# A change to a kernel

A Trainium2 kernel in raw Bass. Each change is traced through the code before it is run; then its result is given, and at the end why.

## The inputs

From the reference program:

~~~python
D_MODEL = 1024
BATCH = 1
SEQ = 1024
DEPTH = 1
DEC_BATCH = 8
DEC_SEQ = 1
PAST_LEN = 8192
PAGE_SIZE = 128
MIX_WIDTH = D_MODEL
HEAD_DIM = 64
ATTN_WIDTH = MIX_WIDTH // 2
N_HEADS = ATTN_WIDTH // HEAD_DIM
KV_HEADS = 2
REP = N_HEADS // KV_HEADS
WINDOW = 128
ATTN_BLOCK = WINDOW
ATTN_SCALE = HEAD_DIM ** -0.5
ROPE_THETA = 10000.0
SSM_WIDTH = MIX_WIDTH - ATTN_WIDTH
SSM_HEAD_DIM = 64
SSM_HEADS = SSM_WIDTH // SSM_HEAD_DIM
SSM_GROUPS = 2
HEADS_PER_GROUP = SSM_HEADS // SSM_GROUPS
SSM_STATE = 128
CONV_K = 4
CONV_DIM = SSM_WIDTH + 2 * SSM_GROUPS * SSM_STATE
SSD_CHUNK = 128
N_EGROUPS = 4
EXP_PER_GROUP = 8
N_EXPERTS = N_EGROUPS * EXP_PER_GROUP
TOP_K = 2
EXPERT_FF = D_MODEL // 8
EPS = 1e-6
Q_END = N_HEADS * HEAD_DIM
K_END = Q_END + KV_HEADS * HEAD_DIM
V_END = K_END + KV_HEADS * HEAD_DIM
Z_END = V_END + SSM_WIDTH
XBC_END = Z_END + CONV_DIM
IN_DIM = XBC_END + SSM_HEADS
kernel_name = "hymba_swa_sink_ssd_hiermoe_step"
~~~

The reference program's inputs, by name, type and shape:

~~~text
x_prompt: float32 [1, 1024, 1024]
x_sample: float32 [8, 1, 1024]
cache_win_k: float32 [1, 8, 128, 2, 64]
cache_win_v: float32 [1, 8, 128, 2, 64]
state_conv: float32 [1, 8, 3, 1024]
state_ssm: float32 [1, 8, 8, 64, 128]
norm1: float32 [1, 1024]
w_in: float32 [1, 1024, 2312]
q_norm: float32 [1, 64]
k_norm: float32 [1, 64]
sinks: float32 [1, 8]
conv_w: float32 [1, 4, 1024]
conv_b: float32 [1, 1024]
dt_bias: float32 [1, 8]
a_log: float32 [1, 8]
d_skip: float32 [1, 8]
ssm_norm: float32 [1, 512]
w_out: float32 [1, 1024, 1024]
norm2: float32 [1, 1024]
w_grp: float32 [1, 1024, 4]
b_grp: float32 [1, 4]
w_exp: float32 [1, 1024, 32]
b_exp: float32 [1, 32]
w_gate: float32 [1, 32, 1024, 128]
w_up: float32 [1, 32, 1024, 128]
w_down: float32 [1, 32, 128, 1024]
~~~

## The kernel

This version passes the check below. Parts that the changes do not touch are left out, as marked.

~~~python
from contextlib import ExitStack
import numpy as np
import concourse.bass as bass
from concourse import mybir
from concourse.alu_op_type import AluOpType as ALU
F32 = mybir.dt.float32
BF16 = mybir.dt.bfloat16
I32 = mybir.dt.int32
U32 = mybir.dt.uint32
ACT = mybir.ActivationFunctionType
AX = mybir.AxisListType
P = 128
D = 1024
KC = D // P
SEQ = 1024
TILES = SEQ // P
DEC = 8
TOKENS = SEQ + DEC
# ... lines 19 to 23 left out
SH, SG, SP_, SN = 8, 2, 64, 128
CK = 4
CD = SH * SP_ + 2 * SG * SN
CC = CD // P
# ... lines 28 to 33 left out
NG, EPG = 4, 8
NE = NG * EPG
# ... lines 36 to 39 left out
ROWS = P - DEC
OVER_TILES = 2 * SEQ // (ROWS + 1)
SLOT_TILES = NE + OVER_TILES
EMPTY = 8192
RING = 4
CREDIT = 2
C_ID, C_TRI, C_STRICT, C_ONES, C_BAND, C_IOTA, C_CHOICE = 0, 128, 256, 384, 512, 768, 768 + NE
C_SLOT = C_CHOICE + 2 * (TILES + 1)
C_RANK = C_SLOT + 1
C_DEAL = C_SLOT + 3
C_END = C_DEAL + P
# ... lines 51 to 72 left out
def shape_constants():
# ... lines 74 to 79 left out
    c[:, C_BAND:C_BAND + P] = np.where(q > r, 0.0, -BIG)
    c[:, C_BAND + P:C_BAND + 2 * P] = np.where(q <= r, 0.0, -BIG)
# ... lines 82 to 89 stand in the diff
    c[:, C_DEAL + ROWS:C_DEAL + P] = 2 * SEQ + np.arange(DEC)
    return c
# ... lines 92 to 96 left out
    return np.concatenate([np.cos(ang), np.sin(ang)], axis=1).astype(np.float32)
def layer_kernel(nc, I, O):
    with ExitStack() as ctx:
        def sb(name, shape, dt=F32):
            return ctx.enter_context(nc.sbuf_tensor(name, shape, dt))
# ... lines 102 to 108 stand in the diff
        cum_dram = nc.dram_tensor("cum_dram", (P, SH), F32, kind="Internal").ap()
        mix_dram = nc.dram_tensor("mix_dram", (TILES, P, D), F32, kind="Internal").ap()
        con = sb("con", [P, C_END])
        ident, tri, strict, ones = (con[:, c:c + P] for c in (C_ID, C_TRI, C_STRICT, C_ONES))
# ... lines 113 to 115 left out
        w_route = sb("w_route", [P, KC, NG + NE])
# ... lines 117 to 122 left out
        norm2 = sb("norm2_sb", [P, D])
# ... lines 124 to 128 left out
        cum_rows = sb("cum_rows", [P, D])
        tT = sb("tT", [P, KC, P])
        xT = [tT, sb("xT1", [P, KC, P])]
# ... lines 132 to 134 left out
        rstd = sb("rstd", [P, 16])
# ... lines 136 to 140 left out
        kT = sb("kT", [P, 2, P])
# ... lines 142 to 146 left out
        mix_back = [sb(f"mix_back{u}", [P, KC, P]) for u in range(2)]
# ... lines 148 to 151 left out
        cv = sb("cv", [P, CC, P])
# ... lines 153 to 157 left out
        xd = sb("xd", [P, SH, SP_])
# ... lines 159 to 176 left out
        both = sb("both", [P, NE])
        counted = sb("counted", [P, NE])
# ... lines 179 to 189 left out
        flat_raw = raw[:, :, :].rearrange("p c n -> p (c n)")
        st_conv = flat_raw[0:DEC * (CK - 1), 0:CD]
        st_raw = cum_rows[0:DEC, :]
        st_acc = sb("st_acc", [P, CC, DEC])
        st_tmp = sb("st_tmp", [P, CC, DEC])
# ... lines 195 to 213 left out
        PAIRS = 2 * (TILES + 1)
        slot_tab = sb("slot_tab", [P, SLOT_TILES], I32)
        gate_tab = sb("gate_tab", [P, SLOT_TILES])
        EARLY = 2 * TILES
        etile_i = sb("etile_i", [1, OVER_TILES], I32)
        over_i = sb("over_i", [1, 1], I32)
# ... lines 220 to 226 stand in the diff
                   for half in (flat_s[:, D:2 * D], flat_xc, flat_raw[:, 0:2 * P])]
        over_sel = [half[:, :].rearrange("p (i r) -> p i r", r=P)
                    for half in (flat_pT[:, 0:THIRD * P], flat_pT[:, THIRD * P:2 * THIRD * P], flat_xc[:, 0:THIRD * P])]
        flat_onehot = onehot[:, :, :, :].rearrange("p a b e -> p (a b) e")
        flat_gate = gate[:, :, :].rearrange("p a b -> p (a b)")
# ... lines 232 to 234 left out
        nt = flat_xd[:, 0:4 * NE].rearrange("p (a e) -> p a e", a=4)
        ecmp = flat_cv[0:1, 0:OVER_TILES * NE].rearrange("p (j e) -> p j e", e=NE)
        etile = flat_cv[0:1, OVER_TILES * NE:OVER_TILES * (NE + 1)]
        def arena(at, n):
# ... lines 239 to 250 stand in the diff
        late_wgu = [flat_pT[:, 0:2 * D].rearrange("p (a k f) -> p a k f", a=2, k=KC), arena(15 * D, 2 * D).rearrange("p (a k f) -> p a k f", a=2, k=KC)]
        late_wd = [t[:, :], arena(17 * D, D)]
        idx_in = [sb(f"idx_in{w}", [P, 1], I32) for w in range(RING)]
# ... lines 254 to 257 left out
        S = {}
        for name in ("ssq xs xm xT tapa tapc projq projk projz proja projc qe qkv vc rawa dtp dl dta z rawc cumm cum ecd qsq qs qkr qkt qkc "
                     "se smax pexp prob ptm pta ptb pv at convd xcs xtm xtk xdt xde xd rmin rexpd cbm md ydm yf "
# ... lines 261 to 270 stand in the diff
            V[name] = sem("o_" + name)
        x_in = [sem(f"x_in{u}") for u in range(2)]
# ... lines 273 to 275 left out
        t_out = sem("t_out")
# ... lines 277 to 282 left out
        e_x = [sem(f"e_x{w}") for w in range(4)]
# ... lines 284 to 286 left out
        first_in, con_in, w_q, w_kv, w_z, late_in = (sem(name) for name in ("first_in", "con_in", "w_q", "w_kv", "w_z", "late_in"))
        w_x = [sem(f"w_x{half}") for half in range(2)]
        outs = sem("outs")
        block = ctx.enter_context(nc.Block())
        def now(eng, names, tile):
            for name in names.split():
                eng.wait_ge(S[name], tile + (CREDIT + 1))
# ... lines 294 to 302 stand in the diff
            return (1, 7)[c] if i == 0 else (4, 3)[c]
        def back(i):
            return x[(ORDER[i] + 1) % 2] if ORDER[i] < TILES else st_raw
        def back_landed(tile):
            return 32 * (tile // 2 + 1)
        def credit(eng, names):
            for name in names.split():
                eng.sem_inc(S[name], CREDIT)
# ... lines 311 to 315 left out
        def _(sp):
# ... lines 317 to 475 left out
            sp.wait_ge(T["ch"], DEC)
            load_first(3)
            sp.wait_ge(T["ssmT"], 2)
            sp.dma_start(O["ssm_prompt"].rearrange("a b (c l) p n -> (a b l p) c n", l=2), st_turned).then_inc(outs, 16)
            load_next_back(7)
# ... lines 481 to 487 stand in the diff
            for u in range(2):
                sp.wait_ge(e_x[u], 16)
            load_down(expert(RING - 2, EPG - 1), late_wd[0]).then_inc(e_w_late, 16)
            with sp.Fori(1, NE // RING - 1) as group:
                for w in range(RING):
                    sp.wait_ge(first_in, 32)
                    sp.wait_ge(E_["dn"], RING * group + (w - RING + 2))
# ... lines 495 to 502 left out
            over = sp.value_load(over_i[0:1, 0:1], min_val=0, max_val=OVER_TILES)
# ... lines 504 to 566 left out
        def act_square(act, i):
# ... lines 568 to 573 stand in the diff
            act.activation(tT[:, 0:4, :], bank[5][:, :].rearrange("p (k n) -> p k n", k=4), ACT.Copy).then_inc(S["tt"], 1)
        def act_store_h(act, i):
            tile, n, h = ORDER[i], width(ORDER[i]), back(i)
            now(act, "hres", i)
            act.dma_start(y_prompt[tile * P:tile * P + n, :] if tile < TILES else y_sample, h[0:n, :]).then_inc(h_out[tile % 2] if tile < TILES else late_in, 16)
        def act_residual(act, i):
            act_store_h(act, i)
            act_square(act, i)
        def act_store_t(act, i):
            tile, n = ORDER[i], width(ORDER[i])
            now(act, "td", i)
            act.dma_start(t_dram[tile * P:tile * P + n, :], t[0:n, :]).then_inc(t_out, 16)
        def act_turned_t(act, tile, n):
            now(act, "ttm", tile)
            last(act, "lgm", tile)
            act.activation(tT[:, 0:4, 0:n], bank[5][:, 0:4 * n].rearrange("p (k n) -> p k n", k=4), ACT.Copy)
            act.activation(tT[:, 4:8, 0:n], bank[6][:, 0:4 * n].rearrange("p (k n) -> p k n", k=4), ACT.Copy).then_inc(S["tt"], 1)
# ... lines 591 to 594 left out
        def act_router(act, tile, n):
            now(act, "sel", tile)
            act.activation(rexp[0:n, :], lg[0:n, 0:NG], ACT.Exp, bias=rt[0:n, 0:1], accum_out=rt[0:n, 1:2])
            act.activation(rt[0:n, 3:4], e8[0:n, 1:2], ACT.Exp, bias=rt[0:n, 2:3]).then_inc(S["gex"], 1)
        @block.scalar
        def _(act):
# ... lines 601 to 682 left out
            act.activation(keysT[:, 0:4, :].rearrange("p a b -> p (a b)"), bank[0][:, :], ACT.Copy).then_inc(T["kT"], 1)
            act_turned_t(act, 0, P)
            act.wait_ge(T["cv"], 1)
            act.activation(st_xc[:, :, :], st_acc[:, :, :], ACT.Silu).then_inc(T["cv"], 1)
# ... lines 687 to 691 left out
            act_router(act, 1, P)
# ... lines 693 to 699 stand in the diff
            act_residual(act, 3)
            act_store_t(act, 3)
# ... lines 702 to 712 left out
            act_router(act, 4, P)
# ... lines 714 to 739 stand in the diff
                act.activation(sil[u], bank[4 + u][:, 0:P], ACT.Silu).then_inc(E_["sil"], 1)
                if more:
                    act_turned(j + 1, (w + 1) % RING)
                act.wait_ge(E_["dn"], j + 2)
                act.wait_ge(E_["idx"], j + 2)
                if stored is not None:
                    act.wait_ge(e_out[w], stored)
                    act.wait_ge(E_["dec"], j - RING + 1)
                act.activation(yo[w][:, 0:512], bank[6][:, :], ACT.Copy, scale=gate_col[w][:, 0:1]).then_inc(E_["ya"], 1)
# ... lines 749 to 757 left out
            act.wait_ge(T["et"], 1)
            over = act.value_load(over_i[0:1, 0:1], min_val=0, max_val=OVER_TILES)
            with act.If(over > 0):
                act.wait_ge(e_out[0], 16 * NE // RING)
# ... lines 762 to 769 stand in the diff
                    act.activation(yo[0][:, 0:512], bank[6][:, :], ACT.Copy, scale=gate_col[0][:, 0:1])
                    act.activation(yo[0][:, 512:D], bank[7][:, :], ACT.Copy, scale=gate_col[0][:, 0:1]).then_inc(V["ye"], 1)
# ... lines 772 to 818 left out
        def dve_residual(dve, i, c):
            n, h = width(ORDER[i]), back(i)[0:width(ORDER[i]), 512 * c:512 * c + 512]
            now(dve, ("woa", "wob")[c], i)
            if c == 0 and n == P:
                dve.wait_ge(back_in[ORDER[i] % 2], back_landed(ORDER[i]))
            if c == 0 and n == DEC:
                dve.wait_ge(late_in, 48)
            if n == P:
                ins = dve.tensor_tensor(h, h, bank[out_bank(i, c)][:, :], ALU.add)
            else:
                for q in range(2):
                    piece = h[:, 256 * q:256 * q + 256]
                    ins = dve.tensor_tensor(piece, piece, bank[0][64 * c + 32 * q:64 * c + 32 * q + n, 0:256], ALU.add)
            ins.then_inc(S[("hra", "hres")[c]], 1)
# ... lines 833 to 841 stand in the diff
            last(dve, "lgm", i)
            dve.tensor_copy(tT[:, 4:8, :], bank[6][:, :].rearrange("p (k n) -> p k n", k=4)).then_inc(T["lastT"], 1)
        def dve_router(dve, tile, n, slot):
# ... lines 845 to 872 left out
            for k in range(2):
                dve.tensor_scalar(slot("onehot", n)[:, k], con[0:n, C_IOTA:C_IOTA + NE], fi[0:n, 2 + k:3 + k], None, ALU.is_equal)
# ... lines 875 to 881 stand in the diff
            dve.tensor_scalar(rt[0:n, 4:5], rt[0:n, 3:4], 1.0, None, ALU.add)
            dve.drain()
            dve.tensor_tensor(rt[0:n, 4:5], rt[0:n, 4:5], rt[0:n, 1:2], ALU.mult)
            dve.drain()
            dve.reciprocal(slot("gate", n)[:, 0:1], rt[0:n, 4:5])
# ... lines 887 to 893 stand in the diff
            dve.tensor_tensor(counted[0:n, :], counted[0:n, :], both[0:n, :], ALU.add)
        @block.vector
        def _(dve):
# ... lines 897 to 913 left out
            dve.tensor_tensor(xT[0][:, :, :], x_chan[0][:, :, :], bank[7][:, 2 * P:3 * P].unsqueeze(1).to_broadcast([P, KC, P]), ALU.mult).then_inc(S["xT"], 1)
# ... lines 915 to 943 left out
                now(dve, "xT", tile)
# ... lines 945 to 1032 left out
            def slot_of(i):
                return lambda name, n: routed[name][0:n, ORDER[i]]
# ... lines 1035 to 1061 left out
                dve.tensor_copy(keysT[:, 4:8, :].rearrange("p a b -> p (a b)"), bank[1][:, :]).then_inc(T["kT"], 1)
            def dve_scores_top():
# ... lines 1064 to 1071 left out
                dve.drain().then_inc(T["att"], 1)
            def dve_head_scales():
                dve.wait_ge(T["scT"], 1)
                dve.tensor_copy(st_sc[:, :, :], bank[2][:, 0:4 * (2 * DEC + 1)].rearrange("p (c n) -> p c n", c=4))
                dve.tensor_copy(st_zT[:, :, :], bank[2][:, 128:128 + 4 * DEC].rearrange("p (c n) -> p c n", c=4)).then_inc(T["scT"], 1)
# ... lines 1077 to 1083 stand in the diff
            def dve_attention():
                dve.wait_ge(T["att"], 3)
# ... lines 1086 to 1090 left out
                dve.drain().then_inc(T["att"], 1)
            def dve_values(pairs, rhs):
                n = pairs.stop - pairs.start
                dve.drain()
                for a, value in enumerate((con[:, C_CHOICE + pairs.start:C_CHOICE + pairs.stop], flat_gate[:, pairs])):
                    dve.tensor_tensor(rhs[:, :, a, :], flat_onehot[:, pairs, :], value.unsqueeze(2).to_broadcast([P, n, NE]), ALU.mult)
            def dve_select(pairs, sel):
                n = pairs.stop - pairs.start
                dve.drain()
                dve.tensor_tensor(sel, con[:, C_DEAL:C_DEAL + P].unsqueeze(1).to_broadcast([P, n, P]),
                                  flat_rank[:, pairs].unsqueeze(2).to_broadcast([P, n, P]), ALU.is_equal).then_inc(T["part"], 1)
            def dve_choices(pairs, sel, rhs):
                dve_values(pairs, rhs)
                dve_select(pairs, sel)
# ... lines 1105 to 1113 left out
                    dve.tensor_reduce(st_y[:, :, b - 1], st_ch[(b - 1) % 2], AX.X, ALU.add).then_inc(T["hst"], 1)
# ... lines 1115 to 1136 left out
                dve.tensor_tensor(gT[:, :, 0:DEC], st_y[:, :, :], ssm_norm[:, :].unsqueeze(2).to_broadcast([P, 4, DEC]), ALU.mult).then_inc(T["norm"], 1)
            def dve_probs_turned():
                dve.wait_ge(T["att"], 5)
                dve.tensor_copy(ps_T[:, :, :].rearrange("p b h -> p (b h)"), bank[0][:, 0:DEC * NH]).then_inc(T["att"], 1)
# ... lines 1141 to 1149 left out
                dve.tensor_copy(st_turned, bank[0][:, :].rearrange("p (c n) -> p c n", c=4)).then_inc(T["ssmT"], 1)
            def dve_ranked(i):
                n = width(ORDER[i])
                dve_gates(dve, i, n, slot_of(i))
                if n == P:
                    dve_rank(dve, i, n, slot_of(i))
            def dve_routed(i):
                dve_router(dve, i, width(ORDER[i]), slot_of(i))
# ... lines 1158 to 1206 left out
            dve_residual(dve, 5, 1)
            dve_ranked(4)
# ... lines 1209 to 1268 stand in the diff
                dve.tensor_tensor(decoded[DEC_AT:P, :], decoded[DEC_AT:P, :], yo[w][DEC_AT:P, :], ALU.add).then_inc(E_["dec"], 1)
            def dve_expert(j, w, stored, more=True):
                u = w % 2
                dve.wait_ge(E_["sil"], j + 1)
                dve.tensor_tensor(hidT[u], sil[u], bank[4 + u][:, P:2 * P], ALU.mult).then_inc(E_["hid"], 1)
# ... lines 1274 to 1277 left out
                dve.wait_ge(E_["dn"], j + 2)
                dve.wait_ge(E_["idx"], j + 2)
                if stored is not None:
# ... lines 1281 to 1289 stand in the diff
            for w in range(RING):
                j = NE - RING + w
                dve_expert(j, w, 16 * (j // RING), w < RING - 1)
            dve_decoded(NE - 1, RING - 1)
            over = dve.value_load(over_i[0:1, 0:1], min_val=0, max_val=OVER_TILES)
# ... lines 1295 to 1321 left out
                dve.tensor_copy(gate_tab[:, NE:NE + OVER_TILES], bank[1][:, OVER_TILES:2 * OVER_TILES]).then_inc(T["over"], 1)
                with dve.Fori(0, OVER_TILES) as j:
                    dve.wait_ge(V["sil"], j + 1)
                    dve.tensor_tensor(hidT[0], sil[0], bank[4][:, P:2 * P], ALU.mult).then_inc(V["hid"], 1)
# ... lines 1326 to 1330 left out
        def _(pool):
# ... lines 1332 to 1347 left out
                pool.tensor_tensor(xT[u][:, :, 0:n], x_chan[u][:, :, 0:n], rstd_row[:, 0:n].unsqueeze(1).to_broadcast([P, KC, n]), ALU.mult).then_inc(S["xT"], 1)
# ... lines 1349 to 1354 left out
                last(pool, "td", tile)
# ... lines 1356 to 1368 left out
                pool.tensor_tensor(xd[:, :, :], xtok[:, :, :], d_skip[:, :].unsqueeze(2).to_broadcast([P, SH, SP_]), ALU.mult).then_inc(S["xd"], 1)
# ... lines 1370 to 1403 left out
                pool.tensor_tensor(st_r[:, :, :].rearrange("p a b -> p (a b)"), st_n[:, :, :].rearrange("p a b -> p (a b)"), neg_half[:, 0:SG * DEC], ALU.pow).then_inc(T["norm"], 1)
# ... lines 1405 to 1410 left out
            def fetch_index(idx, j):
                return pool.tensor_copy(idx[:, :], slot_tab[:, bass.ds(j, 1)])
            def fetch_out(w, j):
                fetch_index(idx_out[w], j)
# ... lines 1415 to 1421 stand in the diff
            def pool_expert(group, w, left=NE):
                j = RING * group + w
                pool.wait_ge(E_["idx"], j + 2)
                if left > RING:
# ... lines 1426 to 1432 stand in the diff
                pool.wait_ge(E_["yd"], j + 2)
                if left > 1:
                    ins = fetch_out((w + 1) % RING, expert(w + 1, group))
                if left > RING + 1:
                    ins = fetch_index(idx_in[(w + 1) % RING], expert(w + 1, group + 1))
# ... lines 1438 to 1458 stand in the diff
            with pool.Fori(1, NE // RING - 2) as group:
                for w in range(RING):
# ... lines 1461 to 1463 left out
            pool.wait_ge(T["et"], 1)
            over = pool.value_load(over_i[0:1, 0:1], min_val=0, max_val=OVER_TILES)
            with pool.If(over > 0):
                pool.wait_ge(T["over"], 5)
# ... lines 1468 to 1471 left out
                    pool.sem_inc(E_["free"], 1)
# ... lines 1473 to 1477 left out
                    pool.sem_inc(E_["free"], 1)
# ... lines 1479 to 1482 left out
        def pe_turn_x(pe, src, ids, n, banks, done):
            for k in range(KC):
                cols = src.rearrange("t (p k) -> t k p", k=KC)[:, k, :]
                ins = pe.transpose(bank[banks[k // 4]][:, (k % 4) * n:(k % 4 + 1) * n], cols, ids)
            ins.then_inc(done, 1)
        def project(pe, u, out, n, cols, landed=()):
# ... lines 1489 to 1496 left out
            now(pe, "xT", tile)
# ... lines 1498 to 1506 left out
        def pe_q(pe, tile, u, n, landed=()):
# ... lines 1508 to 1511 left out
            now(pe, "xT", tile)
            project(pe, u, bank[0][0:n, :], n, slice(0, Q_END), landed).then_inc(S["projq"], 1)
        def pe_kv(pe, tile, u, n, landed=()):
# ... lines 1515 to 1518 left out
        def pe_xbc(pe, tile, u, n, half, chunks=(0, 1, 2, 3)):
# ... lines 1520 to 1529 left out
        def pe_z(pe, tile, u, n, landed=()):
# ... lines 1531 to 1534 left out
        def pe_out(pe, tile, c, ks=range(KC)):
            i = ORDER.index(tile)
            for k in ks:
                if k == 0:
                    if c == 0:
                        pe.wait_ge(back_in[tile % 2], back_landed(tile))
                    if tile > 1:
                        now(pe, ("hra", "hres")[c], ORDER.index(tile - 1))
                ins = pe.matmul(bank[out_bank(i, c)][:, :], mix_back[tile % 2][:, k, :], w_out[:, k, 512 * c:512 * c + 512], start=k == 0, stop=k == KC - 1)
                if k == KC - 1:
                    ins.then_inc(S[("woa", "wob")[c]], 1)
        def pe_out_decode(pe, k):
            if k == 0:
                pe.wait_ge(T["att"], 8)
                pe.wait_ge(T["ssmT"], 2)
            if k == REP:
                pe.wait_ge(T["norm"], 5)
            for c in range(4):
                ins = pe.matmul(bank[0][32 * c:32 * c + DEC, 0:256], mix[:, k, 0:DEC], w_out[:, k, 256 * c:256 * c + 256], start=k == 0, stop=k == KC - 1)
                if k == KC - 1 and c % 2 == 1:
                    ins.then_inc(S[("woa", "wob")[c // 2]], 1)
        def pe_turn_t(pe, tile, n):
            now(pe, "hres", tile)
            last(pe, "tt", tile)
# ... lines 1559 to 1570 stand in the diff
        def _(pe):
            pe.sem_inc(scored, 4)
# ... lines 1573 to 1718 left out
            def pe_final_state():
# ... lines 1720 to 1723 left out
                ins.then_inc(T["ssmT"], 1)
            def pe_state_mean():
                pe.wait_ge(T["norm"], 1)
                pe.matmul(bank[2][:, 0:4 * DEC], ones, st_g2[:, :, :].rearrange("p a b -> p (a b)"), start=True, stop=True).then_inc(T["norm"], 1)
            def pe_choices(some, sel, rhs, start=True, stop=True):
                for i in some:
                    lhs, at = sel(i)
                    cols = rhs(i)
                    ins = pe.matmul(bank[1][:, 0:cols.shape[1]], lhs[:, at, :], cols, start=start and i == some[0], stop=stop and i == some[-1])
# ... lines 1733 to 1739 stand in the diff
            def pe_turned(i):
                pe_turn_t(pe, i, width(ORDER[i]))
            def pe_routed(i):
                pe_router(pe, i, width(ORDER[i]))
            def pe_ranked(i):
                pe_rank(pe, i, width(ORDER[i]))
# ... lines 1746 to 1783 left out
            pe_state_mean()
# ... lines 1785 to 1825 stand in the diff
                    for k in range(KC):
                        ins = pe.matmul(out[:, a * P:(a + 1) * P], gu[:, a, k, :], xgT[w % 2][:, k, :], start=k == 0, stop=k == KC - 1)
                ins.then_inc(done, 1)
            def expert_down(w, done, down=None):
                down = wd[w] if down is None else down
                for c in range(2):
                    ins = pe.matmul(bank[6 + c][:, :], hidT[w % 2], down[:, 512 * c:512 * c + 512], start=True, stop=True)
# ... lines 1833 to 1840 stand in the diff
                    pe.wait_ge(e_w[w], 48 * group + 48)
# ... lines 1842 to 1847 stand in the diff
                pe.wait_ge(E_["ya"], j + 1)
                pe.wait_ge(E_["yd"], j + 1)
# ... lines 1850 to 1861 stand in the diff
                pe_choices(range(PAIRS), lambda i: (over_sel[i // THIRD], i % THIRD), lambda i: pair_prod[:, i, 0:2 * OVER_TILES]).then_inc(T["over"], 1)
                pe.wait_ge(T["over"], 5)
                pe.wait_ge(E_["ya"], NE + 1)
# ... lines 1865 to 1871 stand in the diff
                    pe.wait_ge(V["hid"], j + 1)
                    pe.wait_ge(V["ye"], j + 1)
# ... lines 1874 to 1882 left out
    arrays, ins, outs = {}, {}, {}
# ... lines 1884 to 1890 left out
        ins[name] = nc.dram_tensor(f"in_{name}", a.shape, mybir.dt.from_np(a.dtype), kind="ExternalInput").ap()
# ... lines 1892 to 1897 left out
    return tuple(got[name] for name, _ in OUTS)
~~~

## The check

Each version is built for the chip and then run in the instruction-level simulator with its race detector on. The run must end, and the outputs must be finite and agree with the reference within bounds. A version can fail by a data race, a semaphore race, a deadlock, NaN or inf, wrong values, a read of memory that it has not written, or a refusal by the build. The simulator fills memory that was never written with NaN and refuses most reads of bytes that still belong to an earlier tile.

## Change 1, to the kernel above

~~~diff
--- before.py
+++ after.py
@@ -82,8 +82,7 @@
     c[:, C_IOTA:C_IOTA + NE] = np.arange(NE)
     i = np.arange(2 * TILES)
     c[:, C_CHOICE:C_CHOICE + 2 * TILES] = i // 2 * P + r - EMPTY
-    c[0:ROWS, C_SLOT] = EMPTY
-    c[ROWS:P, C_SLOT] = SEQ + np.arange(DEC)
+    c[:, C_SLOT] = EMPTY
     c[:, C_RANK:C_RANK + 2] = 2 * SEQ + r
     slot = np.arange(ROWS)
     c[:, C_DEAL:C_DEAL + ROWS] = slot % 4 * RUNS + slot // 4
@@ -102,7 +101,7 @@
         def sem(name):
             return ctx.enter_context(nc.semaphore(name))
         bank = [ctx.enter_context(nc.psum_tensor(f"bank{n}", [P, 512], F32)) for n in range(8)]
-        t_dram = nc.dram_tensor("t_dram", (TOKENS, D), F32, kind="Internal").ap()
+        t_dram = nc.dram_tensor("t_dram", (SEQ, D), F32, kind="Internal").ap()
         y_prompt = O["y_prompt"].rearrange("a s d -> (a s) d")
         y_sample = O["y_sample"].rearrange("b s d -> (b s) d")
         bc_dram = nc.dram_tensor("bc_dram", (DEC, 4 * P), F32, kind="Internal").ap()
@@ -220,7 +219,7 @@
         flat_pT = pT[:, :, :, :, :].rearrange("p a b c d -> p (a b c d)")
         flat_xc = xc[:, :, :].rearrange("p a b -> p (a b)")
         chosen = flat_s[:, 0:EARLY * 2 * NE].rearrange("p (i a e) -> p i a e", a=2, e=NE)
-        late_chosen = flat_raw[:, 2 * P:2 * P + 4 * NE].rearrange("p (i a e) -> p i a e", a=2, e=NE)
+        late_chosen = flat_raw[:, 2 * P:2 * P + 2 * NE].rearrange("p (i e) -> p i e", e=NE)
         pair_prod = flat_raw[:, 0:PAIRS * NE].rearrange("p (i e) -> p i e", e=NE)
         THIRD = PAIRS // 3
         row_sel = [half[:, :].rearrange("p (i r) -> p i r", r=P)
@@ -239,12 +238,14 @@
             return w_arena[:, at:at + n]
         wgu = [arena(w * 3 * D, 2 * D).rearrange("p (a k f) -> p a k f", a=2, k=KC) for w in range(RING)]
         wd = [arena(w * 3 * D + 2 * D, D) for w in range(RING)]
-        xg = [x[1][:, :], cum_rows[:, :], xT[1][:, :, :].rearrange("p a b -> p (a b)"), tT[:, :, :].rearrange("p a b -> p (a b)")]
+        xg = [x[1][:, :], mix_back[0][:, :, :].rearrange("p a b -> p (a b)"), xT[1][:, :, :].rearrange("p a b -> p (a b)"), tT[:, :, :].rearrange("p a b -> p (a b)")]
         xgT = [arena((12 + u) * D, D).rearrange("p (k f) -> p k f", k=KC) for u in range(2)]
         sil = [arena(14 * D + u * P, P) for u in range(2)]
         hidT = [arena(14 * D + (2 + u) * P, P) for u in range(2)]
         yo = [w_out[:, w, :] for w in range(RING)]
         decoded = w_out[:, RING, :]
+        st_t = mix_back[1][0:DEC, :, :].rearrange("p a b -> p (a b)")
+        st_hT, st_tT = st_acc, st_tmp
         DEC_AT = P - 32
         def expert(w, group):
             return w % RING * EPG + group + w // RING
@@ -261,10 +262,10 @@
                      "stm std ysq ys yg ytm gt conva woa wob hra hres hsq hs td ttm tt lgm sel gex rsel rankm rankd").split():
             S[name] = sem("s_" + name)
         T = {}
-        for name in "lastT init aneg q kT att cv dt xz scT bcT bc bx hup ch hst norm ssmT cnt part slots et over".split():
+        for name in "lastT init aneg q kT att cv dt dct scT bcT bc bx hup ch hst norm ssmT cnt part slots et over".split():
             T[name] = sem("m_" + name)
         E_ = {}
-        for name in ("turn xa xd up sil hid dn ready ya yd dec idx free").split():
+        for name in ("turn xa xd up sil hid dn ya yd dec idx free").split():
             E_[name] = sem("e_" + name)
         V = {}
         for name in ("turn xe up sil hid dn ye").split():
@@ -294,9 +295,7 @@
         def last(eng, names, tile):
             for name in names.split():
                 eng.wait_ge(S[name], tile + CREDIT)
-        ORDER = (*range(TILES - 2), TILES, TILES - 2, TILES - 1)
-        def ranked(i):
-            return i - (i > ORDER.index(TILES))
+        ORDER = tuple(range(TILES + 1))
         def width(tile):
             return P if tile < TILES else DEC
         def out_bank(i, c):
@@ -481,7 +480,7 @@
             sp.wait_ge(outs, N_OUTS)
             for one in expert_weights(expert(RING - 1, EPG - 1), late_wgu[1], late_wd[1]):
                 one.then_inc(e_w_late, 16)
-            sp.wait_ge(t_out, 16 * (TILES + 1))
+            sp.wait_ge(t_out, 16 * TILES)
             now(sp, "ttm", TILES)
             sp.wait_ge(late_in, 64)
             sp.dma_start(decoded[ROWS:P, :], y_sample).then_inc(dec_in, 16)
@@ -568,6 +567,10 @@
             n = width(ORDER[i])
             now(act, "hres", i)
             act.activation(junk[0:n, :], back(i)[0:n, :], ACT.Square, scale=D ** -0.5, accum_out=stat[0:n, 13 + i % 2:14 + i % 2]).then_inc(S["hsq"], 1)
+        def act_turned_rows(act, i):
+            now(act, "ttm", i)
+            act.activation(st_hT[:, 0:4, :], bank[5][:, 0:4 * DEC].rearrange("p (k n) -> p k n", k=4), ACT.Copy)
+            act.activation(st_hT[:, 4:8, :], bank[6][:, 0:4 * DEC].rearrange("p (k n) -> p k n", k=4), ACT.Copy).then_inc(S["tt"], 1)
         def act_turned_half(act, i):
             now(act, "ttm", i)
             last(act, "lgm", i)
@@ -693,7 +696,7 @@
             act_residual(act, 2)
             act_store_t(act, 2)
             act_turned_t(act, 2, P)
-            act.wait_ge(T["xz"], 1)
+            act.wait_ge(T["scT"], 3)
             act_state(0)
             act_state(1)
             act_router(act, 2, P)
@@ -714,26 +717,29 @@
             act_residual(act, 5)
             act_store_t(act, 5)
             act_turned_t(act, 5, P)
+            act_router(act, 5, P)
             act_residual(act, 6)
-            act_turned_t(act, 6, DEC)
-            act_router(act, 5, P)
             act_store_t(act, 6)
-            act_router(act, 6, DEC)
-            act_residual(act, 7)
+            act_turned_t(act, 6, P)
+            act_router(act, 6, P)
+            act_square(act, 7)
+            act_turned_half(act, 7)
+            act_store_h(act, 7)
             act_store_t(act, 7)
-            act_turned_t(act, 7, P)
             act_router(act, 7, P)
             act_square(act, 8)
-            act_turned_half(act, 8)
+            act_turned_rows(act, 8)
             act_store_h(act, 8)
-            act_store_t(act, 8)
-            act_router(act, 8, P)
+            act_router(act, 8, DEC)
             act.sem_inc(E_["ya"], 1)
             act.sem_inc(V["ye"], 1)
             act.wait_ge(outs, N_OUTS)
+            act.wait_ge(T["dct"], 1)
+            for u in range(2):
+                act.activation(xgT[u][:, :, ROWS:P], bank[2][:, 0:KC * DEC].rearrange("p (k n) -> p k n", k=KC), ACT.Copy)
             def act_turned(j, w):
                 act.wait_ge(E_["turn"], j + 1)
-                act.activation(xgT[w % 2][:, 0:4, :].rearrange("p a b -> p (a b)"), bank[w % 2 * 2][:, :], ACT.Copy).then_inc(E_["xa"], 1)
+                act.activation(xgT[w % 2][:, 0:4, 0:ROWS], bank[w % 2 * 2][:, 0:4 * ROWS].rearrange("p (k f) -> p k f", k=4), ACT.Copy).then_inc(E_["xa"], 1)
             def act_expert(j, w, stored, more=True):
                 u = w % 2
                 act.wait_ge(E_["up"], j + 1)
@@ -762,8 +768,8 @@
                 act.wait_ge(E_["dec"], NE)
                 with act.Fori(0, OVER_TILES) as j:
                     act.wait_ge(V["turn"], j + 1)
-                    act.activation(xgT[0][:, 0:4, :].rearrange("p a b -> p (a b)"), bank[0][:, :], ACT.Copy)
-                    act.activation(xgT[0][:, 4:8, :].rearrange("p a b -> p (a b)"), bank[1][:, :], ACT.Copy).then_inc(V["xe"], 1)
+                    act.activation(xgT[0][:, 0:4, 0:ROWS], bank[0][:, 0:4 * ROWS].rearrange("p (k f) -> p k f", k=4), ACT.Copy)
+                    act.activation(xgT[0][:, 4:8, 0:ROWS], bank[1][:, 0:4 * ROWS].rearrange("p (k f) -> p k f", k=4), ACT.Copy).then_inc(V["xe"], 1)
                     act.wait_ge(V["up"], j + 1)
                     act.activation(sil[0], bank[4][:, 0:P], ACT.Silu).then_inc(V["sil"], 1)
                     act.wait_ge(V["dn"], j + 2)
@@ -833,9 +839,9 @@
         def dve_norm2(dve, i):
             n = width(ORDER[i])
             now(dve, "hs", i)
-            if i > 0:
+            if 0 < i < TILES:
                 dve.wait_ge(t_out, 16 * i)
-            dve.scalar_tensor_tensor(out=t[0:n, :], in0=back(i)[0:n, :], scalar=rstd[0:n, 13 + i % 2:14 + i % 2], in1=norm2[0:n, :],
+            dve.scalar_tensor_tensor(out=t[0:n, :] if n == P else st_t, in0=back(i)[0:n, :], scalar=rstd[0:n, 13 + i % 2:14 + i % 2], in1=norm2[0:n, :],
                                      op0=ALU.mult, op1=ALU.mult).then_inc(S["td"], 1)
         def dve_turned_t(dve, i):
             now(dve, "ttm", i)
@@ -875,7 +881,7 @@
             dve.drain()
             if n < P:
                 return
-            last(dve, "rankm", ranked(tile))
+            last(dve, "rankm", tile)
             dve.tensor_tensor(both[0:n, :], slot("onehot", n)[:, 0], slot("onehot", n)[:, 1], ALU.add).then_inc(S["rsel"], 1)
         def dve_gates(dve, tile, n, slot):
             now(dve, "gex", tile)
@@ -887,7 +893,7 @@
             dve.drain()
             dve.tensor_tensor(slot("gate", n)[:, 1:2], slot("gate", n)[:, 0:1], rt[0:n, 3:4], ALU.mult)
         def dve_rank(dve, tile, n, slot):
-            now(dve, "rankm", ranked(tile))
+            now(dve, "rankm", tile)
             dve.tensor_tensor(rprod[0:n, :, :], slot("onehot", n), bank[7][0:n, 0:NE].unsqueeze(1).to_broadcast([n, 2, NE]), ALU.mult).then_inc(S["rankd"], 1)
             dve.drain()
             dve.tensor_reduce(slot("rank", n), rprod[0:n, :, :], AX.X, ALU.add)
@@ -1077,7 +1083,7 @@
                 dve.wait_ge(T["cv"], 2)
                 dve.drain()
                 dve.tensor_tensor(st_dx[:, :, :], st_xT, st_sc[:, :, 0:DEC], ALU.mult)
-                dve.drain().then_inc(T["xz"], 1)
+                dve.drain().then_inc(T["scT"], 1)
             def dve_rows_bc():
                 dve.wait_ge(T["bcT"], 1)
                 dve.tensor_copy(st_bc, bank[2][0:DEC, :]).then_inc(T["bcT"], 1)
@@ -1209,60 +1215,66 @@
             dve_norm2(dve, 5)
             dve_state_out()
             dve_residual(dve, 6, 0)
+            dve_routed(5)
             dve_residual(dve, 6, 1)
-            dve_residual(dve, 7, 0)
-            dve_routed(5)
+            dve_ranked(5)
             dve_norm2(dve, 6)
-            dve_ranked(5)
-            dve_routed(6)
-            dve_residual(dve, 7, 1)
-            dve_norm2(dve, 7)
-            dve_ranked(6)
             dve_choices(slice(0, EARLY // 2), row_sel[0], chosen[:, 0:EARLY // 2])
             dve_choices(slice(EARLY // 2, EARLY - 4), row_sel[1][:, 0:EARLY // 2 - 4, :], chosen[:, EARLY // 2:EARLY - 4])
-            dve_choices(slice(EARLY, PAIRS), row_sel[2], late_chosen)
+            dve_residual(dve, 7, 0)
+            dve_routed(6)
+            dve_ranked(6)
+            dve_residual(dve, 7, 1)
+            dve_choices(slice(EARLY - 4, EARLY - 2), row_sel[1][:, EARLY // 2 - 4:EARLY // 2 - 2, :], chosen[:, EARLY - 4:EARLY - 2])
+            dve_turned_t(dve, 7)
+            dve_norm2(dve, 7)
+            dve_routed(7)
+            dve_gates(dve, 7, P, slot_of(7))
+            dve_values(slice(EARLY - 2, EARLY), chosen[:, EARLY - 2:EARLY])
+            dve_rank(dve, 7, P, slot_of(7))
+            dve_select(slice(EARLY - 2, EARLY), row_sel[1][:, EARLY // 2 - 2:, :])
+            dve.drain().then_inc(T["cnt"], 1)
             dve_residual(dve, 8, 0)
-            dve_routed(7)
             dve_residual(dve, 8, 1)
-            dve_ranked(7)
-            dve_turned_t(dve, 8)
-            dve_choices(slice(EARLY - 4, EARLY - 2), row_sel[1][:, EARLY // 2 - 4:EARLY // 2 - 2, :], chosen[:, EARLY - 4:EARLY - 2])
+            dve.wait_ge(T["slots"], 1)
+            dve.tensor_scalar(slot_tab[:, 0:NE], bank[1][:, 0:NE], con[:, C_SLOT:C_SLOT + 1], None, ALU.add).then_inc(T["slots"], 1)
+            dve.tensor_copy(gate_tab[:, 0:NE], bank[1][:, NE:2 * NE]).then_inc(T["slots"], 1)
+            dve.wait_ge(T["cnt"], 2)
+            dve.tensor_copy(nt[:, 0, :], bank[5][:, 9 * NE:10 * NE])
             dve_norm2(dve, 8)
             dve_routed(8)
-            dve_gates(dve, 8, P, slot_of(8))
-            dve_values(slice(EARLY - 2, EARLY), chosen[:, EARLY - 2:EARLY])
-            dve_rank(dve, 8, P, slot_of(8))
-            dve_select(slice(EARLY - 2, EARLY), row_sel[1][:, EARLY // 2 - 2:, :])
-            dve.drain().then_inc(T["cnt"], 1)
-            dve.wait_ge(T["slots"], 1)
-            dve.tensor_scalar(slot_tab[:, 0:NE], bank[1][:, 0:NE], con[:, C_SLOT:C_SLOT + 1], None, ALU.add)
-            dve.tensor_copy(gate_tab[:, 0:NE], bank[1][:, NE:2 * NE]).then_inc(T["slots"], 1)
-            dve.wait_ge(T["cnt"], 2)
-            dve.tensor_copy(nt[:, 0, :], bank[0][:, 0:NE])
-            dve.drain()
-            dve.tensor_scalar(nt[:, 1, :], nt[:, 0, :], float(ROWS), None, ALU.is_gt)
-            dve.drain()
-            for j in range(2, (TOKENS + ROWS - 1) // ROWS):
-                dve.scalar_tensor_tensor(out=nt[:, 1, :], in0=nt[:, 0, :], scalar=float(ROWS * j), in1=nt[:, 1, :], op0=ALU.is_gt, op1=ALU.add)
-                dve.drain()
-            dve.tensor_tensor_scan(nt[:, 2, :], con[:, C_ONES:C_ONES + NE], nt[:, 1, :], 0.0, ALU.mult, ALU.add)
-            dve.drain()
-            dve.tensor_copy(over_i[:, :], nt[0:1, 2, NE - 1:NE])
-            dve.tensor_tensor(nt[:, 3, :], nt[:, 2, :], nt[:, 1, :], ALU.subtract)
-            dve.tensor_tensor(ecmp, nt[0:1, 2:3, :].to_broadcast([1, OVER_TILES, NE]),
-                              con[0:1, C_IOTA:C_IOTA + OVER_TILES].unsqueeze(2).to_broadcast([1, OVER_TILES, NE]), ALU.is_le)
-            dve.drain()
-            dve.tensor_reduce(etile, ecmp, AX.X, ALU.add)
-            dve.drain()
-            dve.tensor_scalar(etile, etile, float(NE - 1), None, ALU.min)
-            dve.drain()
-            dve.tensor_copy(etile_i[:, :], etile)
-            dve.drain().then_inc(T["et"], 1)
+            def dve_late_gates():
+                dve_gates(dve, 8, DEC, slot_of(8))
+                dve.drain()
+                dve.tensor_tensor(late_chosen, flat_onehot[:, EARLY:PAIRS, :], flat_gate[:, EARLY:PAIRS].unsqueeze(2).to_broadcast([P, 2, NE]), ALU.mult)
+                dve_select(slice(EARLY, PAIRS), row_sel[2])
+                dve.wait_ge(T["slots"], 4)
+                dve.tensor_tensor(gate_tab[:, 0:NE], gate_tab[:, 0:NE], bank[5][:, 8 * NE:9 * NE], ALU.add).then_inc(T["slots"], 1)
+            def dve_over_tiles():
+                dve.tensor_scalar(nt[:, 1, :], nt[:, 0, :], float(ROWS), None, ALU.is_gt)
+                dve.drain()
+                for j in range(2, (TOKENS + ROWS - 1) // ROWS):
+                    dve.scalar_tensor_tensor(out=nt[:, 1, :], in0=nt[:, 0, :], scalar=float(ROWS * j), in1=nt[:, 1, :], op0=ALU.is_gt, op1=ALU.add)
+                    dve.drain()
+            def dve_over_experts():
+                dve.tensor_tensor_scan(nt[:, 2, :], con[:, C_ONES:C_ONES + NE], nt[:, 1, :], 0.0, ALU.mult, ALU.add)
+                dve.drain()
+                dve.tensor_copy(over_i[:, :], nt[0:1, 2, NE - 1:NE])
+                dve.tensor_tensor(nt[:, 3, :], nt[:, 2, :], nt[:, 1, :], ALU.subtract)
+                dve.tensor_tensor(ecmp, nt[0:1, 2:3, :].to_broadcast([1, OVER_TILES, NE]),
+                                  con[0:1, C_IOTA:C_IOTA + OVER_TILES].unsqueeze(2).to_broadcast([1, OVER_TILES, NE]), ALU.is_le)
+                dve.drain()
+                dve.tensor_reduce(etile, ecmp, AX.X, ALU.add)
+                dve.drain()
+                dve.tensor_scalar(etile, etile, float(NE - 1), None, ALU.min)
+                dve.drain()
+                dve.tensor_copy(etile_i[:, :], etile)
+                dve.drain().then_inc(T["et"], 1)
             dve.sem_inc(E_["yd"], 1)
             dve.wait_ge(outs, N_OUTS)
             def dve_turned(j, w):
                 dve.wait_ge(E_["turn"], j + 1)
-                dve.tensor_copy(xgT[w % 2][:, 4:8, :].rearrange("p a b -> p (a b)"), bank[w % 2 * 2 + 1][:, :]).then_inc(E_["xd"], 1)
+                dve.tensor_copy(xgT[w % 2][:, 4:8, 0:ROWS], bank[w % 2 * 2 + 1][:, 0:4 * ROWS].rearrange("p (k f) -> p k f", k=4)).then_inc(E_["xd"], 1)
             def dve_decoded(j, w):
                 dve.wait_ge(E_["ya"], j + 2)
                 dve.wait_ge(E_["yd"], j + 2)
@@ -1281,9 +1293,14 @@
                     dve.wait_ge(e_out[w], stored)
                 dve.tensor_scalar(yo[w][:, 512:D], bank[7][:, :], gate_col[w][:, 0:1], None, ALU.mult).then_inc(E_["yd"], 1)
             dve_turned(0, 0)
+            dve_late_gates()
             dve.wait_ge(dec_in, 16)
             for w in range(RING):
                 dve_expert(w, w, None)
+                if w == 1:
+                    dve_over_tiles()
+                if w == 2:
+                    dve_over_experts()
             with dve.Fori(1, NE // RING - 1) as group:
                 for w in range(RING):
                     dve_expert(RING * group + w, w, 16 * group)
@@ -1415,7 +1432,7 @@
                 return pool.tensor_copy(gate_col[w][:, :], gate_tab[:, bass.ds(j, 1)])
             def gather(into, idx, landed):
                 pool.indirect_dma_start(into, None, t_dram, bass.IndirectOffsetOnAxis(ap=idx[:, :].bitcast(U32), axis=0),
-                                        bounds_check=TOKENS - 1, oob_is_err=False).then_inc(landed, 16)
+                                        bounds_check=SEQ - 1, oob_is_err=False).then_inc(landed, 16)
             def scatter(out, w, landed):
                 pool.indirect_dma_start(y_prompt, bass.IndirectOffsetOnAxis(ap=idx_out[w][:, :].bitcast(U32), axis=0), out, None,
                                         bounds_check=SEQ - 1, oob_is_err=False, compute_op=ALU.add).then_inc(landed, 16)
@@ -1426,7 +1443,6 @@
                     pool.wait_ge(E_["turn"], j + 1)
                     pool.sem_inc(E_["free"], 1)
                     gather(xg[w], idx_in[w], e_x[w])
-                pool.wait_ge(T["slots"], 2)
                 if 1 < left < NE or left == NE and w == RING - 1:
                     pool.wait_ge(e_out[(w + 1) % RING], 16 * (group + (w + 1) // RING))
                 pool.wait_ge(E_["ya"], j + 2)
@@ -1438,21 +1454,20 @@
                 if left > 1:
                     ins.then_inc(E_["idx"], 1)
                 scatter(yo[w], w, e_out[w])
-            pool.wait_ge(late_in, 64)
             pool.wait_ge(outs, N_OUTS)
             for u in range(2):
                 pool.wait_ge(h_out[u], 16 * (TILES // 2))
-            pool.wait_ge(t_out, 16 * (TILES + 1))
-            pool.sem_inc(E_["ready"], 1)
+            pool.wait_ge(t_out, 16 * TILES)
             pool.wait_ge(T["slots"], 2)
             gather(xg[0], slot_tab[:, 0:1], e_x[0])
             for w in range(1, RING):
-                fetch_index(idx_in[w], expert(w, 0))
-            fetch_out(0, 0).then_inc(E_["idx"], 1)
+                ins = fetch_index(idx_in[w], expert(w, 0))
+            ins.then_inc(E_["idx"], 1)
             pool.wait_ge(E_["idx"], 1)
             for w in range(1, RING):
                 gather(xg[w], idx_in[w], e_x[w])
-            pool.wait_ge(e_x[0], 16)
+            pool.wait_ge(T["slots"], 5)
+            fetch_out(0, 0)
             fetch_index(idx_in[0], expert(0, 1)).then_inc(E_["idx"], 1)
             for w in range(RING):
                 pool_expert(0, w)
@@ -1559,12 +1574,12 @@
             pe_turn_x(pe, back(tile)[0:n, :], ident[0:n, 0:n], n, (5, 6), S["ttm"])
         def pe_router(pe, tile, n):
             now(pe, "tt", tile)
-            last(pe, "rankd", ranked(tile))
+            last(pe, "rankd", tile)
             for k in range(KC):
-                ins = pe.matmul(bank[7][0:n, 0:NG + NE], tT[:, k, 0:n], w_route[:, k, :], start=k == 0, stop=k == KC - 1)
+                ins = pe.matmul(bank[7][0:n, 0:NG + NE], tT[:, k, :] if n == P else st_hT[:, k, :], w_route[:, k, :], start=k == 0, stop=k == KC - 1)
             ins.then_inc(S["lgm"], 1)
         def pe_rank(pe, tile, n):
-            now(pe, "rsel", ranked(tile))
+            now(pe, "rsel", tile)
             pe.matmul(bank[7][0:n, 0:NE], strict[0:n, 0:n], both[0:n, :], start=True, stop=False)
             pe.matmul(bank[7][0:n, 0:NE], ones[:, 0:n], counted[:, :], start=False, stop=True).then_inc(S["rankm"], 1)
         @block.tensor
@@ -1733,7 +1748,7 @@
                 return ins
             half = EARLY // 2
             def pairs(i):
-                return (chosen[:, i] if i < EARLY else late_chosen[:, i - EARLY]).rearrange("p a e -> p (a e)")
+                return chosen[:, i].rearrange("p a e -> p (a e)")
             def early(i):
                 return row_sel[i // half], i % half
             front, rear = range(KC // 2), range(KC // 2, KC)
@@ -1785,41 +1800,50 @@
             pe_out(pe, 5, 1, rear)
             pe_ranked(4)
             pe_turned(5)
-            for k in range(KC):
+            pe_out(pe, 6, 0)
+            pe_routed(5)
+            pe_out(pe, 6, 1)
+            pe_ranked(5)
+            pe_turned(6)
+            pe_out(pe, 7, 0)
+            pe_routed(6)
+            pe_out(pe, 7, 1, front)
+            pe_ranked(6)
+            pe_out(pe, 7, 1, rear)
+            for k in range(3):
                 pe_out_decode(pe, k)
-                pe_out(pe, 6, 0, (k,))
-            pe_routed(5)
-            pe_turned(6)
-            pe_out(pe, 6, 1, front)
-            pe_ranked(5)
-            pe_out(pe, 6, 1, range(KC // 2, KC - 2))
-            pe_routed(6)
-            pe_out(pe, 6, 1, range(KC - 2, KC))
-            pe_out(pe, 7, 0, front)
             pe_turned(7)
-            pe_out(pe, 7, 0, rear)
+            for k in range(3, 5):
+                pe_out_decode(pe, k)
+            pe.wait_ge(T["lastT"], 1)
             pe_routed(7)
+            for k in range(5, KC):
+                pe_out_decode(pe, k)
             pe.wait_ge(T["part"], 1)
             pe_choices(range(0, half), early, pairs, stop=False)
-            pe_out(pe, 7, 1, front)
+            pe.wait_ge(T["part"], 2)
+            pe_choices(range(half, EARLY - 4), early, pairs, start=False, stop=False)
             pe.wait_ge(T["part"], 3)
-            pe_choices(range(half, EARLY - 4), early, pairs, start=False, stop=False)
-            pe_choices(range(EARLY, PAIRS), lambda i: (row_sel[2], i - EARLY), pairs, start=False, stop=False)
-            pe_out(pe, 7, 1, rear)
+            pe_choices(range(EARLY - 4, EARLY - 2), early, pairs, start=False, stop=False)
             pe_ranked(7)
+            pe.wait_ge(T["part"], 4)
+            pe_choices(range(EARLY - 2, EARLY), early, pairs, start=False).then_inc(T["slots"], 1)
             pe_turned(8)
-            pe.wait_ge(T["lastT"], 1)
+            pe.wait_ge(T["cnt"], 1)
+            pe.matmul(bank[5][:, 9 * NE:10 * NE], ones, counted[:, :], start=True, stop=True).then_inc(T["cnt"], 1)
             pe_routed(8)
-            pe.wait_ge(T["part"], 4)
-            pe_choices(range(EARLY - 4, EARLY - 2), early, pairs, start=False, stop=False)
-            pe_ranked(8)
-            pe.wait_ge(T["part"], 5)
-            pe_choices(range(EARLY - 2, EARLY), early, pairs, start=False).then_inc(T["slots"], 1)
-            pe.wait_ge(T["cnt"], 1)
-            pe.matmul(bank[0][:, 0:NE], ones, counted[:, :], start=True, stop=True).then_inc(T["cnt"], 1)
+            now(pe, "td", 8)
+            for k in range(KC):
+                ins = pe.transpose(bank[2][:, k * DEC:(k + 1) * DEC], st_t.rearrange("t (p k) -> t k p", k=KC)[:, k, :], i8)
+            ins.then_inc(T["dct"], 1)
+            def pe_late_gates():
+                pe.wait_ge(T["part"], 5)
+                for a in range(2):
+                    ins = pe.matmul(bank[5][:, 8 * NE:9 * NE], row_sel[2][:, a, :], late_chosen[:, a], start=a == 0, stop=a == 1)
+                ins.then_inc(T["slots"], 1)
             pe.sem_inc(E_["dn"], 1)
             pe.sem_inc(V["dn"], 1)
-            pe.wait_ge(T["et"], 1)
+            pe.wait_ge(T["slots"], 3)
             def expert_up(w, out, done, gu=None):
                 gu = wgu[w] if gu is None else gu
                 for a in range(2):
@@ -1833,8 +1857,8 @@
                 ins.then_inc(done, 1)
             def pe_turn(j, w, gathered):
                 pe.wait_ge(e_x[w], gathered)
-                pe_turn_x(pe, xg[w], ident, P, (w % 2 * 2, w % 2 * 2 + 1), E_["turn"])
-            def pe_expert(j, w, group, more=True, late=None):
+                pe_turn_x(pe, xg[w][0:ROWS, :], ident[0:ROWS, 0:ROWS], ROWS, (w % 2 * 2, w % 2 * 2 + 1), E_["turn"])
+            def pe_expert(j, w, group, more=True, late=None, first=False):
                 pe.wait_ge(E_["xa"], j + 1)
                 pe.wait_ge(E_["xd"], j + 1)
                 if late is None:
@@ -1842,6 +1866,8 @@
                 else:
                     pe.wait_ge(e_w_late, 96)
                 expert_up(w, bank[4 + w % 2], E_["up"], None if late is None else late_wgu[late])
+                if first:
+                    pe_late_gates()
                 if more:
                     pe_turn(j + 1, (w + 1) % RING, 16 * group + (16 if w < RING - 1 else 32))
                 pe.wait_ge(E_["hid"], j + 1)
@@ -1850,12 +1876,13 @@
                 expert_down(w, E_["dn"], None if late is None else late_wd[late])
             pe_turn(0, 0, 16)
             for w in range(RING):
-                pe_expert(w, w, 0)
+                pe_expert(w, w, 0, first=w == 0)
             with pe.Fori(1, NE // RING - 1) as group:
                 for w in range(RING):
                     pe_expert(RING * group + w, w, group)
             for w in range(RING):
                 pe_expert(NE - RING + w, w, NE // RING - 1, w < RING - 1, w - (RING - 2) if w >= RING - 2 else None)
+            pe.wait_ge(T["et"], 1)
             over = pe.value_load(over_i[0:1, 0:1], min_val=0, max_val=OVER_TILES)
             with pe.If(over > 0):
                 pe.wait_ge(T["over"], 3)
@@ -1865,7 +1892,7 @@
                 pe.wait_ge(E_["yd"], NE + 1)
                 with pe.Fori(0, OVER_TILES) as j:
                     pe.wait_ge(o_x, 16 * j + 16)
-                    pe_turn_x(pe, xg[0], ident, P, (0, 1), V["turn"])
+                    pe_turn_x(pe, xg[0][0:ROWS, :], ident[0:ROWS, 0:ROWS], ROWS, (0, 1), V["turn"])
                     pe.wait_ge(V["xe"], j + 1)
                     pe.wait_ge(o_w, 48 * j + 48)
                     expert_up(0, bank[4], V["up"])
~~~

### Trace

1. Hunks in order.
- `C_SLOT` becomes EMPTY on every row. `t_dram` shrinks to SEQ rows. `late_chosen` becomes [P,2,NE].
- `xg[1]` moves from `cum_rows` to `mix_back[0]`. `st_t` is `mix_back[1][0:8]`, `st_hT` is `st_acc`, and `st_tT` is not read in any printed line.
- `xz` folds into `scT`; `dct` is new; `ready` is dropped. `ORDER` becomes 0..8, so decode is last.
- SP and Pool wait for 16*TILES on `t_out`. ACT gains `act_turned_rows` (bank 5/6 to `st_hT`) and copies of bank 2 into `xgT[u][:, :, ROWS:P]`; the turned copies cover 0:ROWS.
- DVE is reordered, with late gates and overflow counting moved into the expert phase.
- Pool drops its `late_in` and `e_x[0]` waits and adds `slots` 5. PE is reordered: counts go to bank 5 columns 288:320, decode transposes to bank 2, late gates to bank 5 columns 256:288.

2. Decode slot semantics. `C_RANK` gives decode pairs rank 2*SEQ+r, and `C_DEAL` columns ROWS..P hold 2*SEQ+0..7, so `row_sel[2]` sends token r to slot 120+r. The slot index there is now 8192, beyond SEQ-1, so gather and scatter skip those rows. The early sum gives gate 0 in them, and `gate_tab[:, 0:NE] + bank[5][:, 8 * NE:9 * NE]` adds the decode gates. The values agree.

3. Who writes `xgT[:, :, 120:128]` before `expert_up` reads it? ACT does, before `act_turned(0,0)` on its FIFO queue. PE waits for `xa` >= j+1, so the columns are present, and later copies touch only 0:120. The arena range 12D..14D lies above the four weight slots, which end at 12D.

4. Bank 2 hazard. `pe_turn(1, ...)` overwrites banks 2 and 3 after `pe.wait_ge(E_["xa"], j + 1)` with j=0. That increment follows ACT's bank 2 copies, so they are ordered. Banks 0 and 1 for `pe_turn(0)` are protected by hres 8 (waited in `pe_turned(8)`) and by `pe.wait_ge(T["slots"], 3)`, which comes after both DVE reads of bank 1.

5. New gather target `mix_back[0]`: its last reader is `pe_out(6, ...)`. Pool waits for `t_out` 128, and store 7 needs td 7, which needs hres 7, so every use of tile 6 precedes it. `x[1]` is freed by h_out[0] = 64 together with the same `t_out` wait, since `dve_norm2(6)` and `pe_turned(6)` read it too. `tT` is read last by `pe_routed(7)`, and `slots` 2 needs the later `pe_choices`. `st_raw` is no longer a gather target, so dropping `late_in` exposes nothing there.

6. `st_t` overwrites `mix_back[1]` in `dve_norm2(8)`. DVE has already taken wob 7 in `dve_residual(7,1)`, so PE has finished reading it. PE transposes it after `now(pe, "td", 8)`, that is td >= 11. The definition of `i8` is in left-out lines.

7. Deadlock check around late gates. Pool issues four gathers after slots 2, then waits for slots 5. PE turns tile 0; DVE runs `dve_turned(0,0)`, then the late select, giving `part` its fifth count. PE runs `expert_up(0)`, waits for part 5 and brings slots to 4; DVE adds the fifth. Pool then raises idx to 2, which ACT and DVE need for j=0. No cycle.

8. Credits with the new order. PE's `last(rankd, 8)` needs 10 = 2+8, given by ranks 0..7. `last(tt, 8)` needs 10, and `act_turned_half(7)` is the eighth increment. `part` counts 1, 2, 3, 4 match the four PE waits. `scT` goes PE 1, DVE 2, DVE drain 3, and ACT's wait of 3 matches. `late_in` reaches 48+16 = 64. The tile 6 and 7 chain also moves: `dve_routed(6)` needs lgm 6, which follows `pe_out(7,0)`, and that needs only hra 6, issued earlier.

9. Bank 5 at the end of routing. PE issues:
- `pe_turned(8)`, writing banks 5 and 6 columns 0:32 and raising ttm;
- `pe.wait_ge(T["cnt"], 1)`;
- `pe.matmul(bank[5][:, 9 * NE:10 * NE], ones, counted[:, :], ...)`;
- `pe_routed(8)`, which is the first to wait for tt 8.

On ttm 8, ACT runs `act.activation(st_hT[:, 0:4, :], bank[5][:, 0:4 * DEC]...)`. Is there an edge between that read and the counts matmul?

10. The only wait in between is `cnt` 1. DVE raises it with `dve.drain().then_inc(T["cnt"], 1)`, ahead of `dve_residual(dve, 8, 0)`. `pe_turned(8)` itself waits for hres 8, which DVE raises later, so `cnt` is already 1. PE goes straight into the matmul while ttm releases ACT. The tt wait comes one instruction too late, and nothing printed orders the pair.

11. The columns differ (0:32 against 288:320), but both cover all 128 partitions of bank 5. The Trainium skill on PSUM states that TensorE writing and ScalarE reading one bank × quadrant at once is a `PSUM_COLLISION`, disjoint columns included, with wrong data for the reader. `start=True` clears only bits, so the stored transposes themselves are not changed.

12. A second pair sits in the same place. DVE's `dve.tensor_copy(nt[:, 0, :], bank[5][:, 9 * NE:10 * NE])` waits for cnt 2 and not for tt 8, so it too may meet ACT's bank 5 read. The skill counts reads against reads as collisions.

13. The previous version put the counts in bank 0, which ACT's turned copy did not touch. The other new bank 5 use is ordered: late gates follow `pe_routed(8)`, which waits tt 8, and DVE's read of them precedes hid 1, while `expert_up(1)` into bank 5 comes after PE's hid 1 wait.

14. Overflow count: `nt[:, 0, :]` is read later by the same engine, `et` follows a drain, and PE now waits for `et` before its `value_load`. SP's wait before its load lies in left-out lines.

15. Weighing: slots, credits, columns and gather targets close. What remains is the counts matmul into bank 5 against ACT's decode copy, met during routing before any expert runs. The forecast is a data race of the PSUM bank kind. The doubt is whether disjoint columns of one bank are counted as a conflict by the detector; if not, the version should pass.

Verdict before the run: it fails with a data race (chance of passing: 37 in 100).

### Result

The version failed with a data race.

~~~text
PsumBankConflict: PSUM bank conflict (core 0): Activation READ(bank5) and the earlier PE WRITE(bank5) both use PSUM bank 5, partitions 0-31, and nothing orders them: the earlier instruction is PE instruction #1641 and engine Activation is only synchronized with PE instructions through #1640.
Prior Instruction I-4757 :  PE Matmult wait:S[m_cnt]>=1 out=[dt.float32@bank5_set+288:[[512, 128], [1, 32]]] in=[dt.float32@counted_set:[[32, 128], [1, 32]], dt.float32@con_set+384:[[949, 128], [1, 128]]] start_tensor_calc=True stop_tensor_calc=True tile_size=(128, 128) tile_position=(0, 0)  update:S[m_cnt]++1
Current Instruction I-1054 : ACT Activation wait:S[s_ttm]>=11 out=[dt.float32@st_acc_set:[[64, 128], [1, 32]]] in=[dt.float32@bank5_set:[[512, 128], [1, 32]], 0, 1, 0] func=ActivationFunctionType.Copy 
~~~

## Trying a fix

Steps 9 to 11 found it. In the message, PE's write at `bank5_set+288` under `m_cnt` is the counts matmul, and the Activation read under `s_ttm` >= 11 is the first copy of `act_turned_rows`. A `tt` wait for 8 before the matmul orders this pair and the one in step 12.

~~~diff
--- before.py
+++ after.py
@@ -1831,4 +1831,5 @@
             pe_turned(8)
             pe.wait_ge(T["cnt"], 1)
+            now(pe, "tt", 8)
             pe.matmul(bank[5][:, 9 * NE:10 * NE], ones, counted[:, :], start=True, stop=True).then_inc(T["cnt"], 1)
             pe_routed(8)
~~~

ACT raises `tt` to 11 after both bank copies, and DVE reads the counts only after `cnt` 2, so both bank 5 pairs become ordered. No cycle appears: `act_turned_rows(act, 8)` needs `ttm` 8, and nothing that DVE does after its `cnt` 2 wait. No count changes. The doubt is a second fault hidden behind the first, in the moved gather target, the decode copies or the late gates, where some lines are left out. Passing is more likely than not. Chance of passing: 76 in 100.

The patched version passed the check.

The run confirms that the `tt` wait removes the reported bank conflict and that no second fault hid behind it; the patched version was not run on a chip. The patch cures the fault and keeps the whole change. It gives up the overlap of the counts matmul, and of the DVE work behind `cnt` 2, with ACT's two copies. Placing the matmul below `pe_routed(8)`, which already waits for `tt` 8, is another place to mend.

## Why change 1 failed

The deciding rule is on the PSUM page of the Trainium skill: two engines may not use the same bank × 32-partition quadrant at once, reads and writes alike, whatever the columns. Before the change the counts matmul wrote bank 0 and followed `pe_routed(8)`, whose `tt` wait put it after ACT's copies. On a chip an overlap would do harm: the skill measured `PSUM_COLLISION` and wrong data for the reader, disjoint columns included.

The trace in hindsight. The forecast was right. Steps 9 to 11 decided it, and they hold: the satisfied `cnt` wait, the late `tt` wait and the shared bank. Step 8's remark that `pe_out(7,0)` needs only hra 6 leaves out its `back_in` wait, which changes nothing here. Step 13 names only bank 0 as the older protection; there the matmul also stood behind `pe_routed(8)`.

The message settles step 15's doubt: disjoint columns of one bank count as a conflict. Step 12's second pair, DVE's count read against ACT's copy, is not named in the message. In the patched version it is ordered as well, because `cnt` 2 now follows `tt` 8. Step 6 left `i8` to unprinted lines, and step 14 left SP's wait; step 8's first `scT` increment by PE is also unprinted.

To carry over. When a matmul moves into a PSUM bank that another engine is still evacuating, and the two share a 32-partition quadrant, check that the matmul is ordered after that evacuation, whatever columns each side uses. A wait already satisfied before the transposes does not order the two.
